# A change to a kernel

A Trainium2 kernel in Tile for eight cores. Each change is traced through the code before it is run; then its result is given, and at the end why.

## The inputs

From the reference program:

~~~python
D_MODEL = 1024
BATCH = 1
SEQ = 1024
DEPTH = 1
CHUNK = 64
EPS = 1e-6
GDN_HEADS = 4
GDN_DK = 128
GDN_DV = 128
GDN_CONV = 4
ATT_HEADS = 8
ATT_DH = 64
ATT_BAND = 9
REL_CLIP = 128
D_FF = 2816
FFN_CONV = 3
KEY_A = GDN_HEADS * GDN_DK
VAL_A = GDN_HEADS * GDN_DV
WIDTH_B = ATT_HEADS * ATT_DH
IN_SIZES = (KEY_A, KEY_A, VAL_A, VAL_A, GDN_HEADS, GDN_HEADS,
            WIDTH_B, WIDTH_B, WIDTH_B, D_MODEL, D_MODEL)
IN_SPLITS = tuple(sum(IN_SIZES[:i + 1]) for i in range(len(IN_SIZES) - 1))
D_IN = sum(IN_SIZES)
CONV_A = 2 * KEY_A + VAL_A
kernel_name = "hybrid_gdn_bandattn_convffn"
_drawn_inputs = setup_float32
def setup_float32(seed: int = 0) -> dict:
    key = jax.random.key(0)
    ks = jax.random.split(key, 20)
    f32 = jnp.float32
    nrm = lambda k, shape, s: jax.random.normal(k, shape, f32) * s
    gain = lambda k, shape: 1.0 + 0.02 * jax.random.normal(k, shape, f32)
    dt = jnp.exp(jax.random.uniform(ks[4], (DEPTH, GDN_HEADS), f32, np.log(1e-3), np.log(1e-1)))
    return {
        "x": nrm(ks[0], (BATCH, SEQ, D_MODEL), 1.0),
        "norm_mix_w": gain(ks[1], (DEPTH, D_MODEL)),
        "w_in": nrm(ks[2], (DEPTH, D_MODEL, D_IN), D_MODEL ** -0.5),
        "conv_qkv_w": nrm(ks[3], (DEPTH, GDN_CONV, CONV_A), GDN_CONV ** -0.5),
        "a_log": jnp.log(jax.random.uniform(ks[5], (DEPTH, GDN_HEADS), f32, 1.0, 16.0)),
        "dt_bias": dt + jnp.log(-jnp.expm1(-dt)),
        "gdn_norm_w": gain(ks[6], (DEPTH, GDN_DV)),
        "w_branch_a": nrm(ks[7], (DEPTH, VAL_A, D_MODEL), VAL_A ** -0.5),
        "w_branch_b": nrm(ks[8], (DEPTH, WIDTH_B, D_MODEL), WIDTH_B ** -0.5),
        "rel_bias": nrm(ks[9], (DEPTH, ATT_HEADS, 2 * REL_CLIP + 1), 0.5),
        "w_out": nrm(ks[10], (DEPTH, D_MODEL, D_MODEL), D_MODEL ** -0.5),
        "norm_ffn_w": gain(ks[11], (DEPTH, D_MODEL)),
        "w_up": nrm(ks[12], (DEPTH, D_MODEL, 2 * D_FF), D_MODEL ** -0.5),
        "conv_ffn_w": nrm(ks[13], (DEPTH, FFN_CONV, 2 * D_FF), FFN_CONV ** -0.5),
        "conv_ffn_b": nrm(ks[14], (DEPTH, 2 * D_FF), 0.02),
        "w_down": nrm(ks[15], (DEPTH, D_FF, D_MODEL), D_FF ** -0.5),
        "norm_final_w": gain(ks[16], (D_MODEL,)),
    }
def setup_float32(seed=0):
    import zlib
    import numpy as np
    out = dict(_drawn_inputs(seed))
    spreads = {}
    factors = {'norm_mix_w': 4.481,
     'gdn_norm_w': 7.719,
     'norm_ffn_w': 13.458,
     'conv_ffn_b': 13.927,
     'norm_final_w': 8.202,
     'rel_bias': 3.069}
    for name, (base, spread) in spreads.items():
        noise = np.random.default_rng([zlib.crc32(name.encode()), seed]).standard_normal(out[name].shape)
        drawn = base * np.exp(spread * noise) if base else spread * noise
        out[name] = __import__('jax').numpy.asarray(drawn.astype(out[name].dtype))
    for name, factor in factors.items():
        out[name] = (out[name] * factor).astype(out[name].dtype)
    return out
def setup_inputs():
    return {k: jnp.asarray(v).astype(jnp.bfloat16) for k, v in setup_float32(0).items()}
~~~

## The kernel

This version passes the check below.

~~~python
import numpy as np
import ml_dtypes
import concourse.bass as bass
from concourse import mybir
BF = mybir.dt.bfloat16
F32 = mybir.dt.float32
ACT = mybir.ActivationFunctionType
ALU = mybir.AluOpType
AX = mybir.AxisListType
GROUPS = [list(range(8))]
EPS = 1e-6
def input_shard_spec():
    return {}
def _constants():
    i = np.arange(128)
    a, b = i[:, None], i[None, :]
    mats = [
        a == b,
        a + b == 127,
        a <= b,
        a > b,
        np.ones((128, 128)),
        (a > b) & (a // 8 == b // 8),
        (a < b) & (a // 8 == b // 8),
    ]
    for s in (8, 16, 32, 64):
        mats.append(((b // s) % 2 == 1) & (a // s == b // s - 1))
    far = np.zeros((128, 384))
    far[0, :] = 1
    far[1, :64] = 1
    cm = np.zeros((128, 128))
    cm[1, 64:] = -30000.0
    neg = -1e30
    mats += [np.where((a > b) & (a // 8 == b // 8), 0, neg), np.where(a <= b, 0, neg), -1.0 * (a <= b)]
    mats += [far, cm]
    return np.concatenate([np.asarray(m, np.float32) for m in mats], axis=1).astype(ml_dtypes.bfloat16)
def kernel(tc, ins, outs):
    nc = tc.nc
    out = outs[0]
    pid = nc.partition_id()
    half = pid % 2
    head = pid // 2
    hoff = half * 512
    consts_np = _constants()
    cdram = nc.inline_tensor(consts_np, name="cmats")
    sel_np = np.zeros((8, 128, 2), np.float32)
    for r in range(8):
        sel_np[r, :, 0] = r % 2
        sel_np[r, :, 1] = r // 2
    seld = nc.inline_tensor(sel_np, name="coresel")
    scratch = nc.dram_tensor("relscratch", [1, 385], BF)
    from contextlib import ExitStack
    with ExitStack() as es:
        cp = es.enter_context(tc.sbuf_pool(name="cp", bufs=1))
        wp = es.enter_context(tc.sbuf_pool(name="wp", bufs=1))
        ps = es.enter_context(tc.psum_pool(name="ps", bufs=1))
        def T(pool, shape, dt, name, **kw):
            return pool.tile(shape, dt, name=name, **kw)
        def gps(shape=(128, 512), dt=F32):
            return ps.tile(list(shape), dt, name="gmm", tag="g", bufs=2)
        def fps(shape=(128, 512), dt=F32):
            return ps.tile(list(shape), dt, name="fmm", tag="f", bufs=1)
        def mps(shape=(128, 512), dt=F32):
            return ps.tile(list(shape), dt, name="pmm", tag="m", bufs=2)
        def dps(shape=(128, 512), dt=F32):
            return ps.tile(list(shape), dt, name="dmm", tag="d", bufs=2)
        def aps(shape=(128, 512), dt=F32):
            return ps.tile(list(shape), dt, name="amm", tag="a", bufs=1)
        def mm(o, l, r, start, stop):
            return nc.tensor.matmul(o, lhsT=l, rhs=r, start=start, stop=stop, skip_group_check=True)
        def after(later, earlier):
            tc.add_manual_dep(later.ins, earlier.ins.name, mybir.DependencyInfo(mybir.DependencyClass.NoSync, mybir.DependencyReason.DATA), reason="issue order")
        def a2a(dst, src, pattern, stream, rep=False):
            with tc.collective(replica_groups=GROUPS, shared_outs=[dst], sems=1, stream=stream) as cc:
                (r,) = cc.sems
                kw = dict(repeat=pattern) if rep else dict(rearrange=pattern)
                inc = cc.remote_dma_broadcast_einops(dst, src, remote_sem=r, **kw)
                cc.wait_inc(r, inc, acquire=[dst])
        nc.scalar.preload_act_table_set("exp_and_others")
        idt = T(cp, [128, 128], BF, "idt")
        ident = idt[:]
        CM = T(cp, [128, consts_np.shape[1] - 128], BF, "cmat")
        anti = CM[:, 0:128]
        mI = CM[:, 128:256]
        mS = CM[:, 256:384]
        ones = CM[:, 384:512]
        bd = CM[:, 512:640]
        bdT = CM[:, 640:768]
        levT = [CM[:, 768 + 128 * i:896 + 128 * i] for i in range(4)]
        ngA = CM[:, 1280:1408]
        ngT = CM[:, 1408:1536]
        nmI = CM[:, 1536:1664]
        far = CM[:, 1664:2048]
        cmb = T(cp, [128, 128], BF, "cmb")
        early = tc.sbuf_pool(name="early", bufs=1)
        ep = early.__enter__()
        xt = T(ep, [128, 1024], BF, "xt")
        xin = ins["x"][0]
        w_in = ins["w_in"][0].rearrange("(k p) c -> p k c", p=128)
        WGm = [T(ep, [128, 8, 128], BF, f"WG{m}") for m in range(4)]
        WAv = T(ep, [128, 8, 72], BF, "WAv")
        vecA = T(cp, [8, 128], BF, "vecA")
        vecB = T(cp, [12, 128], BF, "vecB")
        vecC = T(cp, [1, 128], BF, "vecC")
        vecF = T(cp, [64, 128], BF, "vecF")
        sel = T(cp, [128, 2], F32, "sel")
        hsc = T(cp, [128, 2], BF, "hsc")
        gate_dma = []
        def sdma(out, in_):
            d = nc.sync.dma_start(out=out, in_=in_)
            if gate_dma:
                after(d, gate_dma[0])
            return d
        def load_wg(m, base):
            return sdma(WGm[m][:], w_in[:, :, bass.ds(base + head * 128, 128)])
        sdma(xt[:], xin[bass.ds(pid * 128, 128), :])
        sdma(idt[:], cdram[:, 0:128])
        sdma(vecA[:], ins["norm_mix_w"][0].rearrange("(k p) -> k p", p=128))
        load_wg(1, 512)
        sdma(WAv[:, :, 64:72], w_in[:, :, 2048:2056])
        sdma(WAv[:, :, 0:64], w_in[:, :, bass.ds(2056 + 1024 + pid * 64, 64)])
        for m in (1, 0, 2):
            sdma(vecB[4 * m:4 + 4 * m, :], ins["conv_qkv_w"][0][:, bass.ds(m * 512 + head * 128, 128)])
        sdma(CM[:, 0:512], cdram[:, 128:640])
        sdma(CM[:, 1280:1664], cdram[:, 1408:1792])
        sdma(hsc[:, 0:1], ins["a_log"][0:1, bass.ds(head, 1)].to_broadcast([128, 1]))
        sdma(hsc[:, 1:2], ins["dt_bias"][0:1, bass.ds(head, 1)].to_broadcast([128, 1]))
        sdma(sel[:], seld[bass.ds(pid, 1), :, :].rearrange("o p c -> (o p) c"))
        sdma(vecC[:], ins["gdn_norm_w"][0:1, :])
        nexp = T(cp, [128, 1], F32, "nexp")
        nc.vector.memset(nexp[:], -0.5)
        apc = tc.sbuf_pool(name="ap", bufs=1, side="right")
        apool = apc.__enter__()
        gpc = tc.sbuf_pool(name="gp", bufs=1, side="right")
        gp = gpc.__enter__()
        warm = T(cp, [128, 512], BF, "warm")
        nc.vector.memset(warm[:], 0.0)
        Sg = T(gp, [128, 256], BF, "Sg0")
        nc.vector.memset(Sg[:, 0:128], 0.0)
        qT = T(apool, [128, 1024], BF, "qT")
        kT = T(apool, [128, 1024], BF, "kT")
        vx = T(apool, [128, 8, 128], BF, "vx")
        nc.vector.memset(qT[64:128, :], 0.0)
        nc.vector.memset(kT[64:128, :], 0.0)
        wps = fps()
        for i in range(9):
            mm(wps[:], warm[:, 0:128], warm[:], True, True)
        vcA = T(cp, [128, 8], F32, "vcA")
        vps = dps((128, 8), BF)
        nc.tensor.transpose(vps[:], vecA[:], ident[0:8, 0:8])
        nc.vector.tensor_copy(out=vcA[:], in_=vps[:])
        hTa = [T(ep, [128, 8, 4, 128], BF, f"hTa{q}") for q in range(2)]
        hs = [T(ep, [128, 4, 128], BF, f"hs{q}") for q in range(2)]
        ssq = T(cp, [128, 4], F32, "ssq")
        sqa = T(ep, [128, 512], BF, "sqa")
        sqb = T(ep, [128, 512], BF, "sqb")
        nc.scalar.activation(out=sqa[:], in_=xt[:, 0:512], func=ACT.Square, accum_out=ssq[:, 0:1])
        nc.vector.scalar_tensor_tensor(out=sqb[:], in0=xt[:, 512:1024], scalar=1.0, in1=xt[:, 512:1024], op0=ALU.mult, op1=ALU.mult, accum_out=ssq[:, 1:2])
        nc.gpsimd.tensor_tensor(out=ssq[:, 2:3], in0=ssq[:, 0:1], in1=ssq[:, 1:2], op=ALU.add)
        nc.gpsimd.tensor_scalar(out=ssq[:, 2:3], in0=ssq[:, 2:3], scalar1=1.0 / 1024, scalar2=EPS, op0=ALU.mult, op1=ALU.add)
        nc.gpsimd.tensor_tensor(out=ssq[:, 3:4], in0=ssq[:, 2:3], in1=nexp[:], op=ALU.pow)
        xs = [T(ep, [128, 512], BF, f"xs{q}") for q in range(2)]
        for q in range(2):
            nc.vector.tensor_scalar(out=xs[q][:], in0=xt[:, q * 512:(q + 1) * 512], scalar1=ssq[:, 3:4], scalar2=None, op0=ALU.mult)
            for e in range(2):
                p = (gps if q == 0 else dps)((128, 2, 128), BF)
                for k in range(2):
                    nc.tensor.transpose(p[:, k, :], xs[q][:, (2 * e + k) * 128:(2 * e + k + 1) * 128], ident)
                for k in range(2):
                    kk = 4 * q + 2 * e + k
                    if e == 0:
                        ea0 = nc.scalar.activation(out=hs[q][:, k, :], in_=p[:, k, :], func=ACT.Copy, scale=vcA[:, kk:kk + 1])
                    else:
                        nc.vector.tensor_scalar(out=hs[q][:, 2 + k, :], in0=p[:, k, :], scalar1=vcA[:, kk:kk + 1], scalar2=None, op0=ALU.mult)
            a2a(hTa[q][:].rearrange("p r k c -> p r (k c)"), hs[q][:].rearrange("p k c -> p (k c)"), "R p f -> S p R f", f"h{q}", rep=True)
        def own(k, lo=0, n=4):
            return hTa[k // 4][:, bass.ds(half * 4 + lo, n), k % 4, :]
        nc.vector.tensor_copy(out=WGm[0][0:1, 0, 0:1], in_=hs[1][0:1, 3, 0:1])
        gate_dma.append(load_wg(0, 0))
        load_wg(2, 1024)
        WA = T(ep, [128, 8, 128], BF, "WA")
        for m in range(2):
            sdma(WA[:, :, m * 64:(m + 1) * 64], w_in[:, :, bass.ds(2056 + m * 512 + pid * 64, 64)])
        sdma(CM[:, 512:1280], cdram[:, 640:1408])
        sdma(CM[:, 1664:], cdram[:, 1792:])
        rel = ins["rel_bias"][0]
        sdma(scratch[:, 0:257], rel[bass.ds(pid, 1), :])
        sdma(scratch[:, 257:385].rearrange("o (a b) -> (o a) b", b=1), rel[bass.ds(pid, 1), 256:257].to_broadcast([128, 1]))
        sdma(cmb[:], cdram[:, consts_np.shape[1] - 128:])
        load_wg(3, 1536)
        BT4 = T(cp, [128, 128], BF, "BT4")
        BT3 = T(cp, [128, 128], BF, "BT3")
        def toep(o):
            v = scratch[0:1, o:o + 128]
            return bass.AP(tensor=v.tensor, offset=v.offset, ap=[[1, 128], [1, 128]])
        sdma(BT4[:], toep(1))
        sdma(BT3[:], toep(129))
        sdma(cmb[0:1, :], scratch[0:1, 257:385])
        btm = nc.gpsimd.memset(BT4[0:64, 0:64], -30000.0)
        Wg = T(ep, [128, 8, 256], BF, "Wg")
        for m in range(2):
            sdma(Wg[:, :, m * 128:(m + 1) * 128], w_in[:, :, bass.ds(3592 + m * 1024 + pid * 128, 128)])
        xown = T(wp, [128, 1024], BF, "xown")
        for h in range(2):
            sdma(xown[h * 64:(h + 1) * 64, :], xin[bass.ds(h * 512 + pid * 64, 64), :])
        wbB = T(wp, [128, 4, 1024], BF, "wbB")
        sdma(wbB[:], ins["w_branch_b"][0].rearrange("(k p) c -> p k c", p=128))
        wbA = T(wp, [128, 4, 1024], BF, "wbA")
        sdma(wbA[:], ins["w_branch_a"][0].rearrange("(k p) c -> p k c", p=128))
        wo = T(wp, [128, 8, 1024], BF, "wo")
        sdma(wo[:], ins["w_out"][0].rearrange("(k p) c -> p k c", p=128))
        fr = pid * 352
        wu = T(wp, [128, 8, 704], BF, "wu")
        w_up = ins["w_up"][0].rearrange("(k p) c -> p k c", p=128)
        for g in range(2):
            sdma(wu[:, :, g * 352:(g + 1) * 352], w_up[:, :, bass.ds(g * 2816 + fr, 352)])
        wfin = T(wp, [128, 1024], BF, "wfin")
        sdma(wfin[:], ins["norm_final_w"][:].unsqueeze(0).to_broadcast([128, 1024]))
        nc.vector.memset(vecF[:], 0.0)
        sdma(vecF[32:40, :], ins["norm_ffn_w"][0].rearrange("(k p) -> k p", p=128))
        for g in range(2):
            for j in range(3):
                n = 128 if j < 2 else 96
                r0 = (g * 3 + j) * 4
                sdma(vecF[r0:r0 + 3, 0:n], ins["conv_ffn_w"][0][:, bass.ds(g * 2816 + fr + j * 128, n)])
                sdma(vecF[r0 + 3:r0 + 4, 0:n], ins["conv_ffn_b"][0:1, bass.ds(g * 2816 + fr + j * 128, n)])
        wpt = fps()
        for i in range(10):
            wl = mm(wpt[:], hs[1][:, 0, :], warm[:], True, True)
        nc.vector.memset(vx[:], 0.0)
        vcB = T(cp, [128, 12], F32, "vcB")
        vps = dps((128, 12), BF)
        nc.tensor.transpose(vps[:], vecB[:], ident[0:12, 0:12])
        nc.vector.tensor_copy(out=vcB[:], in_=vps[:])
        dg = [T(cp, [128, 4, 128], BF, f"dg{m}") for m in range(3)]
        for m in (1, 0, 2):
            for i in range(4):
                nc.gpsimd.tensor_scalar(out=dg[m][:, i, :], in0=ident, scalar1=vcB[:, 4 * m + i:4 * m + i + 1], scalar2=1.0, op0=ALU.mult, op1=ALU.mult)
        pk = gps()
        for k in range(8):
            m_ = mm(pk[:].rearrange("p (a b) -> p a b", a=4), WGm[1][:, k, :], own(k), k == 0, k == 7)
            if k == 3:
                for i in range(7):
                    after(mm(wpt[:].rearrange("p (a b) -> p a b", a=4), warm[:, 0:128], hTa[0][:, 0:4, 0, :], True, True), m_)
        pk3 = gps((128, 4))
        for k in range(8):
            mm(pk3[:, 0:3], WGm[1][:, k, :], hTa[k // 4][:, 3, k % 4, 125:128], k == 0, k == 7)
        ab8 = T(gp, [128, 8, 8], F32, "ab")
        for hf in range(2):
            pv = mps((128, 4, 72))
            for c in range(4):
                for k in range(8):
                    m_ = mm(pv[:, c, :], hTa[k // 4][:, hf * 4 + c, k % 4, :], WAv[:, k, :], k == 0, k == 7)
                    if hf == 1 and k == 0 and c == 0:
                        pv1 = m_
            nc.vector.tensor_copy(out=ab8[:, hf * 4:hf * 4 + 4, :], in_=pv[:, :, 64:72])
            nc.vector.tensor_copy(out=vx[:, hf * 4:hf * 4 + 4, bass.ds(half * 64, 64)], in_=pv[:, :, 0:64])
        ea = T(gp, [128, 1], F32, "ea")
        after(nc.scalar.activation(out=ea[:], in_=hsc[:, 0:1], func=ACT.Exp), ea0)
        y = T(gp, [128, 4], F32, "y")
        nc.vector.tensor_tensor(out=y[:], in0=ab8[:, bass.ds(half * 4, 4), bass.ds(head + 4, 1)].squeeze(2), in1=hsc[:, 1:2].to_broadcast([128, 4]), op=ALU.add)
        ny = T(gp, [128, 4], F32, "ny")
        nc.vector.scalar_tensor_tensor(out=ny[:], in0=y[:], scalar=-1.0, in1=y[:], op0=ALU.mult, op1=ALU.min)
        e0 = T(gp, [128, 4], F32, "e0")
        nc.scalar.activation(out=e0[:], in_=ny[:], func=ACT.Exp)
        e1 = T(gp, [128, 4], F32, "e1")
        e1i = nc.scalar.activation(out=e1[:], in_=e0[:], func=ACT.Ln, bias=1.0)
        g = T(gp, [128, 4], F32, "g")
        g0 = nc.vector.scalar_tensor_tensor(out=g[:], in0=y[:], scalar=0.0, in1=e1[:], op0=ALU.max, op1=ALU.add)
        nc.vector.tensor_scalar(out=g[:], in0=g[:], scalar1=ea[:, 0:1], scalar2=-1.0, op0=ALU.mult, op1=ALU.mult)
        eb = T(gp, [128, 4], F32, "eb")
        nc.scalar.activation(out=eb[:], in_=ab8[:, bass.ds(half * 4, 4), bass.ds(head, 1)].squeeze(2), func=ACT.Exp, scale=-1.0)
        nbeta = T(gp, [128, 4], F32, "nbeta")
        nc.vector.tensor_scalar(out=nbeta[:], in0=eb[:], scalar1=-1.0, scalar2=-1.0, op0=ALU.mult, op1=ALU.add)
        nc.vector.reciprocal(out=nbeta[:], in_=nbeta[:])
        gsb = T(gp, [128, 2, 4], BF, "gsb")
        nc.vector.tensor_copy(out=gsb[:, 0, :], in_=g[:])
        gsl = nc.vector.tensor_tensor(out=gsb[:, 1, :], in0=g[:], in1=gsb[:, 0, :], op=ALU.subtract)
        pre = [T(gp, [128, 516], BF, f"pre{m}") for m in range(3)]
        sil = [T(gp, [128, 512], BF, f"sil{m}") for m in range(3)]
        qn = T(gp, [128, 512], BF, "qn")
        kn = T(gp, [128, 512], BF, "kn")
        def proj(m, pf=gps, p=None, p3=None):
            f_ = None
            if p is None:
                p = pf()
                for k in range(8):
                    m_ = mm(p[:].rearrange("p (a b) -> p a b", a=4), WGm[m][:, k, :], own(k), k == 0, k == 7)
                    f_ = f_ or m_
                p3 = pf((128, 4))
                for k in range(8):
                    mm(p3[:, 0:3], WGm[m][:, k, :], hTa[k // 4][:, 3, k % 4, 125:128], k == 0, k == 7)
            nc.scalar.copy(out=pre[m][:, 3:515], in_=p[:])
            nc.vector.tensor_scalar(out=pre[m][:, 0:3], in0=p3[:, 0:3], scalar1=sel[:, 0:1], scalar2=None, op0=ALU.mult)
            return f_
        def conv(m, pf=gps):
            p = pf()
            for j in range(4):
                m_ = mm(p[:], dg[m][:, j, :], pre[m][:, j:j + 512], j == 0, j == 3)
                if j == 0:
                    f_ = m_
            if m == 1:
                after(pv1, m_)
            th = gp.tile([128, 512], F32, name="th", tag="th", bufs=2)
            t_ = nc.scalar.activation(out=th[:], in_=p[:], func=ACT.Tanh, scale=0.5)
            nc.vector.scalar_tensor_tensor(out=sil[m][:], in0=th[:], scalar=1.0, in1=p[:], op0=ALU.add, op1=ALU.mult)
            return t_ if m == 1 else f_
        marks = {}
        def hilo(src, name, split=2):
            t = T(gp, [128, 2, 4], BF, name)
            last = nc.vector.tensor_copy(out=t[:, 0, :], in_=src)
            if split == 2:
                last = nc.vector.tensor_tensor(out=t[:, 1, :], in0=src, in1=t[:, 0, :], op=ALU.subtract)
            marks[name] = last
            return t
        def bcast(t, rhs, split=2, pf=gps):
            pe = pf((128, 4, 128))
            for c in range(4):
                for s in range(split):
                    mm(pe[:, c, :], t[:, s, c:c + 1].to_broadcast([128, 128]), rhs, s == 0, s == split - 1)
            return pe
        def tok_rsqrt(src, eps, name, pf=gps):
            sp = pf((128, 4))
            for c in range(4):
                mm(sp[:, c:c + 1], src[:, c * 128:(c + 1) * 128], ones[:, 0:1], True, True)
            r = T(gp, [128, 4], F32, name)
            nc.vector.tensor_scalar(out=r[:], in0=sp[:], scalar1=eps, scalar2=None, op0=ALU.add)
            marks[name] = nc.gpsimd.tensor_tensor(out=r[:], in0=r[:], in1=nexp[:].to_broadcast([128, 4]), op=ALU.pow)
            return r
        def l2n(m, dst, pf=gps, split=2):
            sq = gp.tile([128, 512], BF, name="sq", tag="sq", bufs=2)
            nc.vector.tensor_tensor(out=sq[:], in0=sil[m][:], in1=sil[m][:], op=ALU.mult)
            r = tok_rsqrt(sq, 4 * EPS, f"rn{m}", pf)
            pe = bcast(hilo(r[:], f"rnb{m}", split), ident, split=split, pf=pf)
            for h in range(2):
                hs = slice(h * 256, (h + 1) * 256)
                marks[f"n{m}{h}"] = nc.vector.tensor_tensor(out=dst[:, hs], in0=sil[m][:, hs], in1=pe[:, 2 * h:2 * h + 2].rearrange("p a b -> p (a b)"), op=ALU.mult)
        def b4(m):
            return m.unsqueeze(1).to_broadcast([128, 4, 128])
        def bc4(ap):
            return ap.unsqueeze(2).to_broadcast([128, 4, 128])
        proj(1, gps, pk, pk3)
        thk = conv(1)
        after(e1i, thk)
        nbs = T(gp, [128, 2, 4], BF, "nbs")
        nc.vector.tensor_copy(out=nbs[:, 0, :], in_=nbeta[:])
        nc.vector.tensor_tensor(out=nbs[:, 1, :], in0=nbeta[:], in1=nbs[:, 0, :], op=ALU.subtract)
        l2n(1, kn, fps)
        after(btm, marks["rn1"])
        after(g0, marks["rnb1"])
        after(marks["n10"], gsl)
        apl = nc.scalar.preload_act_table_set("exp_and_others")
        after(apl, e1i)
        def decay(name, cols, rows, mask):
            pe = gps((128, 4, 128))
            mm(pe[:], ident, b4(mask), True, False)
            for s in range(2):
                mm(pe[:], cols, gsb[:, s, :].unsqueeze(2).to_broadcast([128, 4, 128]), False, False)
                for c in range(4):
                    mm(pe[:, c, :], gsb[:, s, c:c + 1].to_broadcast([128, 128]), rows, False, s == 1)
            d = T(gp, [128, 4, 128], BF, name)
            after(nc.scalar.activation(out=d[:], in_=pe[:], func=ACT.Exp), apl)
            return d
        decA = decay("decA", mI, nmI, ngA)
        decT = decay("decT", nmI, mI, ngT)
        pe = bcast(nbs, ident, pf=dps)
        kb = T(gp, [128, 512], BF, "kb")
        for h in range(2):
            hs = slice(h * 256, (h + 1) * 256)
            kbi = nc.vector.tensor_tensor(out=kb[:, hs], in0=kn[:, hs], in1=pe[:, 2 * h:2 * h + 2].rearrange("p a b -> p (a b)"), op=ALU.mult)
        N1 = [T(gp, [128, 2, 128], BF, f"N1{s}") for s in range(2)]
        N1T = [T(gp, [128, 2, 128], BF, f"N1T{s}") for s in range(2)]
        AnT = T(gp, [128, 4, 128], BF, "AnT")
        p1 = gps((128, 4, 128))
        p2 = gps((128, 4, 128))
        for c in range(4):
            cs = slice(c * 128, (c + 1) * 128)
            mm(p1[:, c, :], kb[:, cs], kn[:, cs], True, True)
            nmm = mm(p2[:, c, :], kn[:, cs], kb[:, cs], True, True)
        def b2(m):
            return m.unsqueeze(1).to_broadcast([128, 2, 128])
        def tri(s, name):
            return gp.tile([128, 2, 128], BF, name=name + str(s), tag=f"tri{s}", bufs=8)
        T1s = []
        for s in range(2):
            ss = slice(2 * s, 2 * s + 2)
            nc.vector.tensor_tensor(out=N1[s][:], in0=p1[:, ss], in1=decA[:, ss], op=ALU.mult)
            nc.vector.tensor_tensor(out=AnT[:, ss], in0=p2[:, ss], in1=decT[:, ss], op=ALU.mult)
            nc.vector.tensor_tensor(out=N1T[s][:], in0=AnT[:, ss], in1=b2(bdT), op=ALU.mult)
            T1, T1T = tri(s, "T1"), tri(s, "T1T")
            nc.vector.tensor_tensor(out=T1[:], in0=N1[s][:], in1=b2(ident), op=ALU.add)
            nc.vector.tensor_tensor(out=T1T[:], in0=N1T[s][:], in1=b2(ident), op=ALU.add)
            T1s.append([T1[:], T1T[:]])
        AM = [T(gp, [128, 4, 128], BF, f"AM{i}") for i in range(4)]
        def mul(s, name, lhsT, rhs, acc=None, dst=None, on=None):
            p = (gps if name[0] != "P" else aps if s == 0 else fps)((128, 2, 128))
            on = ("A" if s == 0 else "V") if on is None else on
            pe_acc = acc is not None and on == "A"
            for c in range(2):
                if pe_acc:
                    mm(p[:, c, :], ident, acc[:, c, :], True, False)
                marks[name + str(s)] = mm(p[:, c, :], lhsT[:, c, :], rhs[:, c, :], not pe_acc, True)
            if dst is None:
                t = tri(s, name)
                dst = t[:]
            if on == "A":
                nc.scalar.copy(out=dst, in_=p[:])
            elif acc is not None:
                nc.vector.tensor_tensor(out=dst, in0=p[:], in1=acc, op=ALU.add)
            else:
                nc.vector.tensor_copy(out=dst, in_=p[:])
            return dst
        st = []
        n2 = []
        for s in range(2):
            n2.append((mul(s, "N2", N1T[s][:], N1[s][:], on="A"), mul(s, "N2T", N1[s][:], N1T[s][:], on="V" if s else "A")))
            st.append(T1s[s])
        for i in range(4):
            nc.gpsimd.tensor_tensor(out=AM[i][:], in0=AnT[:], in1=b4(levT[i]), op=ALU.mult)
        n4 = []
        for s in range(2):
            n4.append(mul(s, "N4T", n2[s][0], n2[s][1]))
            a, b = st[s]
            st[s] = [mul(s, "T2", n2[s][1], a, acc=a), mul(s, "T2T", a, n2[s][1], acc=b, on="V")]
        for s in range(2):
            a, b = st[s]
            st[s] = [mul(s, "T4", n4[s], a, acc=a), mul(s, "T4T", a, n4[s], acc=b, on="A" if s else "V")]
        TnT = T(gp, [128, 4, 128], BF, "Tfin")
        for li in range(4):
            pm = []
            for s in range(2):
                pm.append(mul(s, f"P{li}", AM[li][:, 2 * s:2 * s + 2], st[s][0]))
            for s in range(2):
                a, b = st[s]
                na = mul(s, f"Ta{li}", b, pm[s], acc=a) if li < 3 else None
                nb_ = mul(s, f"TaT{li}", pm[s], b, acc=b, on="A" if s else "V", dst=None if li < 3 else TnT[:, 2 * s:2 * s + 2])
                st[s] = [na, nb_]
        after(proj(0, dps), nmm)
        proj(2, dps)
        after(conv(0, dps), marks["N2T1"])
        after(conv(2, dps), marks["T2T1"])
        dcp = dps((128, 3, 4))
        for idx, w in enumerate((mI, mS, ones)):
            for s in range(2):
                mm(dcp[:, idx, :], w, gsb[:, s, :], s == 0, s == 1)
        dcol = T(gp, [128, 3, 4], F32, "dcol")
        nc.scalar.activation(out=dcol[:], in_=dcp[:], func=ACT.Exp)
        bcol = T(gp, [128, 2, 4], F32, "bcol")
        nc.vector.scalar_tensor_tensor(out=bcol[:, 0, :], in0=nbeta[:], scalar=-1.0, in1=dcol[:, 0, :], op0=ALU.mult, op1=ALU.mult)
        nc.vector.tensor_scalar(out=bcol[:, 1, :], in0=nbeta[:], scalar1=-0.5, scalar2=None, op0=ALU.mult)
        pe = bcast(gsb, mI, pf=dps)
        gamB = T(gp, [128, 512], BF, "gamB")
        nc.scalar.activation(out=gamB[:], in_=pe[:].rearrange("p a b -> p (a b)"), func=ACT.Exp)
        kt = dps((128, 4, 128), BF)
        for c in range(4):
            nc.tensor.transpose(kt[:, c, :], kn[:, c * 128:(c + 1) * 128], ident)
        kbg = T(gp, [128, 4, 128], BF, "kbg")
        kd = T(gp, [128, 4, 128], BF, "kd")
        vb = T(gp, [128, 4, 128], BF, "vb")
        nc.vector.tensor_tensor(out=kbg[:], in0=kt[:], in1=bc4(bcol[:, 0, :]), op=ALU.mult)
        nc.vector.tensor_tensor(out=kd[:], in0=kt[:], in1=bc4(dcol[:, 1, :]), op=ALU.mult)
        vt = dps((128, 4, 128), BF)
        for c in range(4):
            nc.tensor.transpose(vt[:, c, :], sil[2][:, c * 128:(c + 1) * 128], ident)
        nc.vector.tensor_tensor(out=vb[:], in0=vt[:], in1=bc4(bcol[:, 1, :]), op=ALU.mult)
        l2n(0, qn, dps, split=1)
        PT = T(gp, [128, 4, 128], BF, "PT")
        p = dps((128, 4, 128))
        for c in range(4):
            mm(p[:, c, :], kn[:, c * 128:(c + 1) * 128], qn[:, c * 128:(c + 1) * 128], True, True)
        nc.vector.tensor_tensor(out=PT[:], in0=p[:], in1=decT[:], op=ALU.mult)
        qg = T(gp, [128, 512], BF, "qg")
        nc.vector.tensor_tensor(out=qg[:], in0=qn[:], in1=gamB[:], op=ALU.mult)
        for hf in range(2):
            p = mps()
            for k in range(8):
                m_ = mm(p[:].rearrange("p (a b) -> p a b", a=4), WA[:, k, 0:128], hTa[k // 4][:, hf * 4:hf * 4 + 4, k % 4, :], k == 0, k == 7)
                if k == 0 and hf == 1:
                    after(m_, marks["T4T1"])
            nc.scalar.mul(out=qT[0:64, hf * 512:(hf + 1) * 512], in_=p[0:64, :], mul=0.125)
            nc.scalar.copy(out=kT[0:64, hf * 512:(hf + 1) * 512], in_=p[64:128, :])
        wTn = T(gp, [128, 4, 128], BF, "wTn")
        p = gps((128, 4, 128))
        for c in range(4):
            mm(p[:, c, :], kbg[:, c, :], TnT[:, c, :], True, True)
        nc.scalar.mul(out=wTn[:], in_=p[:], mul=-1.0)
        nc.gpsimd.tensor_copy(out=Sg[:, 128:256], in_=ident)
        Ss = [Sg]
        us = []
        for c in range(4):
            p = gps((128, 256))
            mm(p[:, 0:128], TnT[:, c, :], vb[:, c, :], True, False)
            mm(p[:, 0:128], wTn[:, c, :], Ss[c][:, 0:128], False, True)
            mm(p[:, 128:256], wTn[:, c, :], Ss[c][:, 128:256], True, True)
            u = T(gp, [128, 256], BF, f"u{c}")
            nc.scalar.copy(out=u[:], in_=p[:])
            us.append(u)
            d = gps((128, 256))
            mm(d[:], kd[:, c, :], u[:], True, True)
            Sn = T(gp, [128, 256], BF, f"Sg{c+1}")
            nc.vector.scalar_tensor_tensor(out=Sn[:], in0=Ss[c][:], scalar=dcol[:, 2, c:c + 1], in1=d[:], op0=ALU.mult, op1=ALU.add)
            Ss.append(Sn)
        vcC = T(cp, [128, 1], F32, "vcC")
        vps = fps((128, 1), BF)
        nc.tensor.transpose(vps[:], vecC[:], ident[0:1, 0:1])
        nc.vector.tensor_copy(out=vcC[:], in_=vps[:])
        p = fps()
        for k in range(8):
            mm(p[:].rearrange("p (a b) -> p a b", a=4), WGm[3][:, k, :], own(k), k == 0, k == 7)
        zs = T(gp, [128, 512], BF, "zs")
        th = gp.tile([128, 512], F32, name="th", tag="th", bufs=2)
        nc.scalar.activation(out=th[:], in_=p[:], func=ACT.Tanh, scale=0.5)
        nc.vector.scalar_tensor_tensor(out=zs[:], in0=th[:], scalar=1.0, in1=p[:], op0=ALU.add, op1=ALU.mult)
        nc.vector.tensor_scalar(out=zs[:], in0=zs[:], scalar1=vcC[:], scalar2=0.5 * float(np.sqrt(128.0)), op0=ALU.mult, op1=ALU.mult)
        Sall = T(gp, [128, 8, 128], BF, "Sall")
        a2a(Sall[:], Ss[4][:, 0:128], "R p f -> S p R f", "state", rep=True)
        oH = T(gp, [128, 512], BF, "oH")
        ph = gps()
        for c in range(4):
            cs = slice(c * 128, (c + 1) * 128)
            mm(ph[:, cs], Ss[c][:, 128:256], qg[:, cs], True, False)
            mm(ph[:, cs], us[c][:, 128:256], PT[:, c, :], False, True)
        nc.scalar.copy(out=oH[:], in_=ph[:])
        Sin = T(gp, [128, 128], BF, "Sin")
        sini = nc.vector.tensor_scalar(out=Sin[:], in0=Sall[:, bass.ds(head * 2, 1), :].squeeze(1), scalar1=sel[:, 0:1], scalar2=None, op0=ALU.mult)
        oT = gps()
        for c in range(4):
            cs = slice(c * 128, (c + 1) * 128)
            mm(oT[:, cs], Ss[c][:, 0:128], qg[:, cs], True, False)
            mm(oT[:, cs], us[c][:, 0:128], PT[:, c, :], False, False)
            oTl = mm(oT[:, cs], Sin[:], oH[:, cs], False, True)
        sqo = T(gp, [128, 512], BF, "sqo")
        sqi = nc.scalar.activation(out=sqo[:], in_=oT[:], func=ACT.Square)
        oz = T(gp, [128, 512], F32, "oz")
        ozi = nc.vector.tensor_tensor(out=oz[:], in0=oT[:], in1=zs[:], op=ALU.mult)
        ro = tok_rsqrt(sqo, 16384 * EPS, "ro")
        pe = bcast(hilo(ro[:], "rob", 1), ident, split=1)
        oa = T(gp, [128, 512], BF, "oa")
        oai = nc.vector.tensor_tensor(out=oa[:], in0=oz[:], in1=pe[:].rearrange("p a b -> p (a b)"), op=ALU.mult)
        oar = T(apool, [128, 8, 64], BF, "oar")
        a2a(oar[:], oa[:].rearrange("p (s c) -> p s c", s=8), "R p S f -> S p R f", "oa")
        gts = [T(apool, [128, 8, 2, 64], BF, f"gts{i}") for i in range(2)]
        grx = [T(apool, [128, 8, 2, 64], BF, f"grx{i}") for i in range(2)]
        def gate(gi, hf):
            p = fps()
            for k in range(8):
                m_ = mm(p[:].rearrange("p (a b) -> p a b", a=4), Wg[:, k, gi * 128:(gi + 1) * 128], hTa[k // 4][:, hf * 4:hf * 4 + 4, k % 4, :], k == 0, k == 7)
                if k == 0 and gi > 0:
                    after(m_, oTl)
            nc.scalar.activation(out=gts[gi][:, :, hf, :], in_=p[:].rearrange("p (s c) -> p s c", s=8), func=ACT.Tanh, scale=0.5)
        obT = T(apool, [128, 1024], BF, "obT")
        nms = []
        TS = 4
        for t in range(8):
            nb = min(t, 4) + 1
            b0 = 5 - nb
            qs = qT[:, t * 128:(t + 1) * 128]
            nm = apool.tile([128, 3], F32, name="nm", tag="nm", bufs=3)
            rs = apool.tile([128, 3], F32, name="rs", tag="rs", bufs=3)
            Pb = apool.tile([128, 640], BF, name="Pb", tag="Pb", bufs=2)
            dd = dps((128, 2, 128))
            po = dd[:, 1, :]
            parts = [(slice(512, 640), None)]
            if nb > 1:
                S = mps()
                kx = t - 4 + b0
                mm(S[:, b0 * 128:512], qs, kT[:, kx * 128:t * 128], True, False)
                if b0 < 3:
                    mm(S[:, b0 * 128:384], cmb[:], far[:, b0 * 128:384], False, False)
                mm(S[:, 384:512], BT3[:], anti, False, True)
                parts.append((slice(b0 * 128, 512), S))
            Sd = dd[:, 0, :]
            m_ = mm(Sd, qs, kT[:, t * 128:(t + 1) * 128], True, False)
            if t == TS:
                after(m_, oTl)
            mm(Sd, BT4[:], anti, False, True)
            srcs = [Sd] + ([S[:, b0 * 128:512]] if nb > 1 else [])
            for i, (sl, _) in enumerate(parts):
                nms.append(nc.vector.tensor_reduce(out=nm[:, i:i + 1], in_=srcs[i], axis=AX.X, op=ALU.max, negate=True))
            if nb > 1:
                nc.vector.tensor_tensor(out=nm[:, 2:3], in0=nm[:, 0:1], in1=nm[:, 1:2], op=ALU.min)
            if t == TS:
                after(nms[-1], sini)
                after(nms[-2], sini)
            mx = nm[:, 2:3] if nb > 1 else nm[:, 0:1]
            for i, (sl, _) in enumerate(parts):
                e_ = nc.scalar.activation(out=Pb[:, sl], in_=srcs[i], func=ACT.Exp, bias=mx, accum_out=rs[:, i:i + 1])
                if t == TS:
                    after(e_, sqi)
            rr = apool.tile([128, 1], F32, name="rr", tag="rr", bufs=3)
            if nb > 1:
                nc.vector.tensor_tensor(out=rs[:, 2:3], in0=rs[:, 0:1], in1=rs[:, 1:2], op=ALU.add)
            nc.vector.reciprocal(out=rr[:], in_=rs[:, 2:3] if nb > 1 else rs[:, 0:1])
            Pn = apool.tile([128, 640], BF, name="Pn", tag="Pn", bufs=2)
            v_ = nc.vector.tensor_scalar(out=Pn[:, b0 * 128:640], in0=Pb[:, b0 * 128:640], scalar1=rr[:], scalar2=None, op0=ALU.mult)
            if t == TS - 1:
                after(v_, sini)
            tp = aps((128, 640), BF)
            for b in range(b0, 5):
                nc.tensor.transpose(tp[:, b * 128:(b + 1) * 128], Pn[:, b * 128:(b + 1) * 128], ident)
            PTs = apool.tile([128, 640], BF, name="PTs", tag="PTs", bufs=2)
            nc.vector.tensor_copy(out=PTs[:, b0 * 128:640], in_=tp[:, b0 * 128:640])
            for b in range(b0, 5):
                mm(po, vx[:, t - 4 + b, :], PTs[:, b * 128:(b + 1) * 128], b == b0, b == 4)
            nc.scalar.copy(out=obT[:, t * 128:(t + 1) * 128], in_=po)
        obr = T(apool, [128, 8, 2, 64], BF, "obr")
        a2a(obr[:], obT[:].rearrange("p (h s c) -> p h s c", h=2, s=8), "R p h S c -> S p R h c", "ob")
        t1s = []
        oa4 = oar[:].rearrange("p (j two) c -> p j (two c)", two=2)
        for gi in range(2):
            for hf in range(2):
                gate(gi, hf)
            a2a(grx[gi][:].rearrange("p r h c -> p r (h c)"), gts[gi][:].rearrange("p s h c -> p s (h c)"), "R p S f -> S p R f", f"gates{gi}")
        for q in range(2):
            pa = gps((128, 4, 128))
            for ct in range(4):
                col = (q * 4 + ct) * 128
                for j in range(4):
                    mm(pa[:, ct, :], wbA[:, j, col:col + 128], oa4[:, j, :], j == 0, j == 3)
            ga = grx[0][:, q * 4:q * 4 + 4].rearrange("p r h c -> p r (h c)")
            t1 = T(apool, [128, 4, 128], F32, f"t1{q}")
            nc.vector.scalar_tensor_tensor(out=t1[:], in0=ga, scalar=1.0, in1=pa[:], op0=ALU.add, op1=ALU.mult)
            t1s.append(t1)
        vc = T(cp, [128, 64], F32, "vc")
        vps = fps((128, 64), BF)
        nc.tensor.transpose(vps[:], vecF[:], ident[0:64, 0:64])
        nc.vector.tensor_copy(out=vc[:], in_=vps[:])
        early.__exit__(None, None, None)
        wdp = es.enter_context(tc.sbuf_pool(name="wdp", bufs=1, reuse_waits="tile"))
        wd = [T(wdp, [128, 8, 1024], BF, f"wd{j}") for j in range(3)]
        gpc.__exit__(None, None, None)
        mp = es.enter_context(tc.sbuf_pool(name="mp", bufs=1, reuse_waits="tile"))
        obs = T(mp, [128, 4, 128], BF, "obs")
        ob2 = obr[:].rearrange("p (j two) h c -> p j two (h c)", two=2)
        nc.vector.tensor_tensor(out=obs[:], in0=ob2[:, :, 0, :], in1=ob2[:, :, 1, :], op=ALU.add)
        mixT = [T(mp, [128, 4, 128], BF, f"mixT{q}") for q in range(2)]
        for q in range(2):
            pb = mps((128, 4, 128))
            for ct in range(4):
                col = (q * 4 + ct) * 128
                for j in range(4):
                    mm(pb[:, ct, :], wbB[:, j, col:col + 128], obs[:, j, :], j == 0, j == 3)
            gb = grx[1][:, q * 4:q * 4 + 4].rearrange("p r h c -> p r (h c)")
            t2 = mp.tile([128, 4, 128], F32, name="t2", tag="t2", bufs=2)
            nc.vector.scalar_tensor_tensor(out=t2[:], in0=gb, scalar=1.0, in1=pb[:], op0=ALU.add, op1=ALU.mult)
            nc.vector.tensor_tensor(out=mixT[q][:], in0=t1s[q][:], in1=t2[:], op=ALU.add)
        x1 = T(mp, [128, 1024], F32, "x1")
        ss2 = T(mp, [128, 8], F32, "ss2")
        junk = T(mp, [128, 1024], BF, "junk")
        px = [dps(), dps()]
        for q in range(2):
            for n in range(2):
                for k in range(4):
                    mm(px[n][:], mixT[q][:, k, :], wo[:, q * 4 + k, n * 512:(n + 1) * 512], q == 0 and k == 0, q == 1 and k == 3)
        for n in range(2):
            sl = slice(n * 512, (n + 1) * 512)
            nc.vector.scalar_tensor_tensor(out=x1[:, sl], in0=px[n][:], scalar=0.5, in1=xown[:, sl], op0=ALU.mult, op1=ALU.add)
            nc.scalar.activation(out=junk[:, sl], in_=x1[:, sl], func=ACT.Square, accum_out=ss2[:, n:n + 1])
        def rstd2(o, a, b):
            nc.gpsimd.tensor_tensor(out=o, in0=a, in1=b, op=ALU.add)
            nc.gpsimd.tensor_scalar(out=o, in0=o, scalar1=1.0 / 1024, scalar2=EPS, op0=ALU.mult, op1=ALU.add)
            nc.gpsimd.tensor_tensor(out=o, in0=o, in1=nexp[:], op=ALU.pow)
        rstd2(ss2[:, 2:3], ss2[:, 0:1], ss2[:, 1:2])
        h2 = [T(mp, [128, 512], BF, f"h2{n}") for n in range(2)]
        hp = aps((128, 8, 128), BF)
        for n in range(2):
            sl = slice(n * 512, (n + 1) * 512)
            nc.vector.tensor_scalar(out=h2[n][:], in0=x1[:, sl], scalar1=ss2[:, 2:3], scalar2=None, op0=ALU.mult)
            for k in range(4):
                nc.tensor.transpose(hp[:, n * 4 + k, :], h2[n][:, k * 128:(k + 1) * 128], ident)
        h2t = [T(mp, [128, 8, 64], BF, f"h2t{h}") for h in range(2)]
        apc.__exit__(None, None, None)
        late = es.enter_context(tc.sbuf_pool(name="late", bufs=1, side="right", reuse_waits="tile"))
        h2a = [late.tile([128, 8, 8, 64], BF, name=f"h2a{h}", tag=f"big{h}", bufs=1) for h in range(2)]
        for h in range(2):
            nc.vector.tensor_tensor(out=h2t[h][:], in0=hp[:, :, h * 64:(h + 1) * 64], in1=vc[:, 32:40].unsqueeze(2).to_broadcast([128, 8, 64]), op=ALU.mult)
            a2a(h2a[h][:].rearrange("p r k c -> p r (k c)"), h2t[h][:].rearrange("p k c -> p (k c)"), "R p f -> S p R f", f"h2{h}", rep=True)
        w_down = ins["w_down"][0].rearrange("(r q) c -> q r c", q=352)
        for j in range(3):
            n = 128 if j < 2 else 96
            for rr in range(0, 8, 4):
                nc.gpsimd.tensor_copy(out=wd[j][0:1, rr:rr + 1, 0:1], in_=h2a[1][0:1, 0:1, 0, 0:1])
                nc.sync.dma_start(out=wd[j][0:n, rr:rr + 4], in_=w_down[j * 128:j * 128 + n, rr:rr + 4])
        ub = [[T(late, [128, 1026], BF, f"ub{g}{j}") for j in range(3)] for g in range(2)]
        for g in range(2):
            for j in range(3):
                nc.gpsimd.memset(ub[g][j][:, 0:2], 0.0)
        act = [T(late, [128, 1024], BF, f"act{j}") for j in range(3)]
        arx = [T(late, [128, 8, 2, 64], BF, f"arx{j}") for j in range(3)]
        def up_tile(h, j):
            n = 128 if j < 2 else 96
            cv = []
            o = h * 512
            for g in range(2):
                u = ub[g][j]
                base = (g * 3 + j) * 4
                p = (gps if g == 0 else dps)()
                for k in range(8):
                    mm(p[0:n, :], wu[:, k, g * 352 + j * 128:g * 352 + j * 128 + n], h2a[h][:, :, k, :], k == 0, k == 7)
                nc.scalar.copy(out=u[0:n, 2 + o:2 + o + 512], in_=p[0:n, :])
                a = late.tile([128, 512], BF, name="cva", tag=f"cva{g}", bufs=2)
                b = late.tile([128, 512], BF, name="cvb", tag="cvb", bufs=2)
                c = late.tile([128, 512], BF, name="cvc", tag="cvc", bufs=2)
                nc.vector.tensor_scalar(out=a[0:n], in0=u[0:n, 2 + o:514 + o], scalar1=vc[0:n, base + 2:base + 3], scalar2=vc[0:n, base + 3:base + 4], op0=ALU.mult, op1=ALU.add)
                nc.vector.tensor_scalar(out=b[0:n], in0=u[0:n, 1 + o:513 + o], scalar1=vc[0:n, base + 1:base + 2], scalar2=None, op0=ALU.mult)
                nc.vector.tensor_scalar(out=c[0:n], in0=u[0:n, o:512 + o], scalar1=vc[0:n, base:base + 1], scalar2=None, op0=ALU.mult)
                nc.vector.tensor_tensor(out=a[0:n], in0=a[0:n], in1=b[0:n], op=ALU.add)
                nc.vector.tensor_tensor(out=a[0:n], in0=a[0:n], in1=c[0:n], op=ALU.add)
                cv.append(a)
            th = late.tile([128, 512], BF, name="tg", tag="tg", bufs=2)
            nc.scalar.activation(out=th[0:n], in_=cv[0][0:n], func=ACT.Tanh, scale=0.5)
            sg = late.tile([128, 512], BF, name="sgt", tag="sgt", bufs=2)
            nc.vector.scalar_tensor_tensor(out=sg[0:n], in0=th[0:n], scalar=1.0, in1=cv[0][0:n], op0=ALU.add, op1=ALU.mult)
            nc.vector.scalar_tensor_tensor(out=act[j][0:n, o:o + 512], in0=sg[0:n], scalar=0.5, in1=cv[1][0:n], op0=ALU.mult, op1=ALU.mult)
        PD = [mps(), mps()]
        def down_tile(j):
            n = 128 if j < 2 else 96
            for nn in range(2):
                for r in range(8):
                    mm(PD[nn][:], arx[j][0:n, r].rearrange("p h c -> p (h c)"), wd[j][0:n, r, nn * 512:(nn + 1) * 512], j == 0 and r == 0, j == 2 and r == 7)
        for j in range(3):
            up_tile(0, j)
        for j in range(3):
            n = 128 if j < 2 else 96
            up_tile(1, j)
            a2a(arx[j][0:n], act[j][0:n, :].rearrange("p (h s c) -> p h s c", h=2, s=8), "R p h S c -> S p R h c", f"act{j}")
        for j in range(3):
            down_tile(j)
        x3 = T(late, [128, 1024], F32, "x3")
        ss3 = T(late, [128, 8], F32, "ss3")
        for n in range(2):
            sl = slice(n * 512, (n + 1) * 512)
            nc.vector.tensor_tensor(out=x3[:, sl], in0=PD[n][:], in1=x1[:, sl], op=ALU.add)
            nc.scalar.activation(out=junk[:, sl], in_=x3[:, sl], func=ACT.Square, accum_out=ss3[:, n:n + 1])
        rstd2(ss3[:, 2:3], ss3[:, 0:1], ss3[:, 1:2])
        xo = [T(late, [128, 512], BF, f"xo{n}") for n in range(2)]
        xall = [late.tile([128, 8, 512], BF, name=f"xall{n}", tag=f"big{n}", bufs=1) for n in range(2)]
        ov = out[0].rearrange("(h r c) d -> h c r d", h=2, r=8)
        for n in range(2):
            sl = slice(n * 512, (n + 1) * 512)
            nc.vector.scalar_tensor_tensor(out=xo[n][:], in0=x3[:, sl], scalar=ss3[:, 2:3], in1=wfin[:, sl], op0=ALU.mult, op1=ALU.mult)
            a2a(xall[n][:], xo[n][:], "R p f -> S p R f", f"fin{n}", rep=True)
            for h in range(2):
                nc.sync.dma_start(out=ov[h, :, :, sl], in_=xall[n][h * 64:(h + 1) * 64])
~~~

## The check

Each version is built for the chip and then run in the instruction-level simulator with its race detector on. The run must end, and the outputs must be finite and agree with the reference within bounds. A version can fail by a data race, a semaphore race, a deadlock, NaN or inf, wrong values, a read of memory that it has not written, or a refusal by the build. The simulator fills memory that was never written with NaN and refuses most reads of bytes that still belong to an earlier tile. Tile gives a tile its slot at its first write; tiles of one tag take their slots in the order in which the code first writes them, while other ready work may be reordered; a deadlock over slots is found when the kernel is built.

## Change 1, to the kernel above

~~~diff
--- before.py
+++ after.py
@@ -545,10 +545,18 @@
             p = fps()
             for k in range(8):
                 m_ = mm(p[:].rearrange("p (a b) -> p a b", a=4), Wg[:, k, gi * 128:(gi + 1) * 128], hTa[k // 4][:, hf * 4:hf * 4 + 4, k % 4, :], k == 0, k == 7)
-                if k == 0 and gi > 0:
-                    after(m_, oTl)
+                if k == 0:
+                    f_ = m_
+                    if gi > 0:
+                        after(m_, oTl)
             nc.scalar.activation(out=gts[gi][:, :, hf, :], in_=p[:].rearrange("p (s c) -> p s c", s=8), func=ACT.Tanh, scale=0.5)
+            return f_
         obT = T(apool, [128, 1024], BF, "obT")
+        obr = []
+        obh = T(apool, [128, 2, 4, 64], BF, "obh")
+        def obsum(h):
+            o2 = obr[h][:].rearrange("p (j two) c -> p j two c", two=2)
+            return nc.vector.tensor_tensor(out=obh[:, h], in0=o2[:, :, 0, :], in1=o2[:, :, 1, :], op=ALU.add)
         nms = []
         TS = 4
         for t in range(8):
@@ -578,7 +586,10 @@
             for i, (sl, _) in enumerate(parts):
                 nms.append(nc.vector.tensor_reduce(out=nm[:, i:i + 1], in_=srcs[i], axis=AX.X, op=ALU.max, negate=True))
             if nb > 1:
-                nc.vector.tensor_tensor(out=nm[:, 2:3], in0=nm[:, 0:1], in1=nm[:, 1:2], op=ALU.min)
+                v_ = nc.vector.tensor_tensor(out=nm[:, 2:3], in0=nm[:, 0:1], in1=nm[:, 1:2], op=ALU.min)
+                if t == TS:
+                    after(marks["rob"], v_)
+                nmin = v_
             if t == TS:
                 after(nms[-1], sini)
                 after(nms[-2], sini)
@@ -603,24 +614,36 @@
             for b in range(b0, 5):
                 mm(po, vx[:, t - 4 + b, :], PTs[:, b * 128:(b + 1) * 128], b == b0, b == 4)
             nc.scalar.copy(out=obT[:, t * 128:(t + 1) * 128], in_=po)
-        obr = T(apool, [128, 8, 2, 64], BF, "obr")
-        a2a(obr[:], obT[:].rearrange("p (h s c) -> p h s c", h=2, s=8), "R p h S c -> S p R h c", "ob")
+            if t % 4 == 3:
+                ov_ = T(apool, [128, 8, 64], BF, f"obr{t // 4}")
+                a2a(ov_[:], obT[:, t // 4 * 512:t // 4 * 512 + 512].rearrange("p (s c) -> p s c", s=8), "R p S c -> S p R c", f"ob{t // 4}")
+                obr.append(ov_)
         t1s = []
         oa4 = oar[:].rearrange("p (j two) c -> p j (two c)", two=2)
         for gi in range(2):
             for hf in range(2):
-                gate(gi, hf)
+                g11 = gate(gi, hf)
             a2a(grx[gi][:].rearrange("p r h c -> p r (h c)"), gts[gi][:].rearrange("p s h c -> p s (h c)"), "R p S f -> S p R f", f"gates{gi}")
         for q in range(2):
             pa = gps((128, 4, 128))
             for ct in range(4):
                 col = (q * 4 + ct) * 128
                 for j in range(4):
-                    mm(pa[:, ct, :], wbA[:, j, col:col + 128], oa4[:, j, :], j == 0, j == 3)
+                    lastpa = mm(pa[:, ct, :], wbA[:, j, col:col + 128], oa4[:, j, :], j == 0, j == 3)
             ga = grx[0][:, q * 4:q * 4 + 4].rearrange("p r h c -> p r (h c)")
             t1 = T(apool, [128, 4, 128], F32, f"t1{q}")
             nc.vector.scalar_tensor_tensor(out=t1[:], in0=ga, scalar=1.0, in1=pa[:], op0=ALU.add, op1=ALU.mult)
             t1s.append(t1)
+        after(g11, lastpa)
+        obsum(0)
+        pbs = []
+        for q in range(2):
+            pb = mps((128, 4, 128))
+            pbs.append(pb)
+            for ct in range(4):
+                col = (q * 4 + ct) * 128
+                for j in range(4):
+                    lastpa = mm(pb[:, ct, 0:64], wbB[:, j, col:col + 128], obh[:, 0, j, :], j == 0, j == 3)
         vc = T(cp, [128, 64], F32, "vc")
         vps = fps((128, 64), BF)
         nc.tensor.transpose(vps[:], vecF[:], ident[0:64, 0:64])
@@ -630,19 +653,18 @@
         wd = [T(wdp, [128, 8, 1024], BF, f"wd{j}") for j in range(3)]
         gpc.__exit__(None, None, None)
         mp = es.enter_context(tc.sbuf_pool(name="mp", bufs=1, reuse_waits="tile"))
-        obs = T(mp, [128, 4, 128], BF, "obs")
-        ob2 = obr[:].rearrange("p (j two) h c -> p j two (h c)", two=2)
-        nc.vector.tensor_tensor(out=obs[:], in0=ob2[:, :, 0, :], in1=ob2[:, :, 1, :], op=ALU.add)
+        for i in range(9):
+            after(mm(wpt[:], warm[:, 0:128], warm[:], True, True), lastpa)
+        obsum(1)
         mixT = [T(mp, [128, 4, 128], BF, f"mixT{q}") for q in range(2)]
         for q in range(2):
-            pb = mps((128, 4, 128))
             for ct in range(4):
                 col = (q * 4 + ct) * 128
                 for j in range(4):
-                    mm(pb[:, ct, :], wbB[:, j, col:col + 128], obs[:, j, :], j == 0, j == 3)
+                    mm(pbs[q][:, ct, 64:128], wbB[:, j, col:col + 128], obh[:, 1, j, :], j == 0, j == 3)
             gb = grx[1][:, q * 4:q * 4 + 4].rearrange("p r h c -> p r (h c)")
             t2 = mp.tile([128, 4, 128], F32, name="t2", tag="t2", bufs=2)
-            nc.vector.scalar_tensor_tensor(out=t2[:], in0=gb, scalar=1.0, in1=pb[:], op0=ALU.add, op1=ALU.mult)
+            nc.vector.scalar_tensor_tensor(out=t2[:], in0=gb, scalar=1.0, in1=pbs[q][:], op0=ALU.add, op1=ALU.mult)
             nc.vector.tensor_tensor(out=mixT[q][:], in0=t1s[q][:], in1=t2[:], op=ALU.add)
         x1 = T(mp, [128, 1024], F32, "x1")
         ss2 = T(mp, [128, 8], F32, "ss2")
@@ -675,6 +697,8 @@
         for h in range(2):
             nc.vector.tensor_tensor(out=h2t[h][:], in0=hp[:, :, h * 64:(h + 1) * 64], in1=vc[:, 32:40].unsqueeze(2).to_broadcast([128, 8, 64]), op=ALU.mult)
             a2a(h2a[h][:].rearrange("p r k c -> p r (k c)"), h2t[h][:].rearrange("p k c -> p (k c)"), "R p f -> S p R f", f"h2{h}", rep=True)
+        for i in range(9):
+            mm(wpt[:], warm[:, 0:128], h2t[0][:].rearrange("p k c -> p (k c)"), True, True)
         w_down = ins["w_down"][0].rearrange("(r q) c -> q r c", q=352)
         for j in range(3):
             n = 128 if j < 2 else 96
~~~

### Trace

1. The diff, in order.
 - `gate` records its first matmul in `f_` and returns it. PSUM tag `f`.
 - `obr` becomes a list. A new `obh` [128,2,4,64] BF sits in `apool`, and `obsum(h)` adds pairs of source ranks on VectorE.
 - At t == 4, `after(marks["rob"], v_)` is added. `nmin` is set and not used in the printed lines.
 - The single `ob` exchange becomes two, `ob0` after t = 3 and `ob1` after t = 7, into `obr0` and `obr1` [128,8,64].
 - `g11` and `lastpa` are recorded, with `after(g11, lastpa)`. `obsum(0)` and the first-half wbB matmuls go into columns 0:64 of two `mps` tiles.
 - `obs` is removed. Nine matmuls into `wpt` are added, ordered after `lastpa`; then come `obsum(1)` and matmuls into columns 64:128.
 - After the `h2` exchanges, nine matmuls into `wpt` are added with rhs `h2t[0]`.

2. `gate` returning `f_`. `f_` is bound at k == 0 on every call, and the `gi > 0` edge to `oTl` is kept. `g11` ends as the first matmul of `gate(1, 1)`. No access is altered by this hunk.

3. `after(marks["rob"], v_)`: can it close a cycle? `marks["rob"]` is the VectorE copy in `hilo(ro[:], "rob", 1)`. `v_` at t = 4 is the min of `nm`, fed by two reductions over `Sd` and `S`, which are ordered after `sini`, and the `Sd` matmul is ordered after `oTl`. The producers of `sini` are `Sall` and `sel`; those of `oTl` include `Sin`, `oH` and `us`. None descends from `rob`. The slots wanted are a `d` slot (freed by `dd` of t = 2), an `m` slot and an `nm` slot (nm of t = 1). Tile t = 3 waits only for `sini`, through its `Pn`. The edge runs backwards against the text but stays acyclic.

4. Indices of the split exchange. Previously obT column h*512 + s*64 + c went to rank s as (R, h, c). For t = 3, `t // 4 * 512` is 0, giving columns 0:512; for t = 7 it is 512, giving columns 512:1024. Each slice rearranged as (s c) is 8 by 64, and the destination is p, R, c. `obsum(h)` splits R into j by two and sums to [128,4,64], which is the shape of `obh[:, h]`. Both inputs start at partition 0. The sum per (j, h, c) equals the old `obs`. `obsum(0)` runs after the loop has appended both entries, so `obr[0]` and `obr[1]` exist. Both halves of `obh` are written before their matmul reads.

5. Two halves of one bank. `pb` is 128 x 4 x 128 fp32, so 2 KiB: one bank. Question: do the start flags of the second half harm the first? The Trainium skill's PSUM page states that `first_mm` clears the bits of the whole bank on the written quadrants but leaves the data. Each column group (ct, half) runs j = 0 to 3 before the next begins, so for ct = 1, half 0, the group of ct = 0 is already complete. The first-half values remain as data, the second half writes other columns, and `t2` reads the whole bank after both. The values match the old ones.

6. `after(g11, lastpa)`. At that line `lastpa` is the last `pa` matmul, of q = 1. It needs `wbA`, `oar` and a `g` slot. The two `pa` tiles fill the two `g` slots once the earlier users are finished, and neither waits for `gate(1, 1)`: `t1` reads `grx[0]`, fed by gate 0 only. No cycle here.

7. Space. `obr0` plus `obr1` is 2 KiB per partition, the same as the old `obr`; `obh` is 1 KiB, replacing `obs`, though in another pool. Growth is small.

8. The `wpt` matmuls: which tile is `wpt`, and is its slot still free for it? The only printed definition is `wpt = fps()` before the ten matmuls `wl = mm(wpt[:], hs[1][:, 0, :], ...)`. `fps` is `tag="f", bufs=1`: one slot, one bank. The tags add up to g 2 + f 1 + m 2 + d 2 + a 1 = 8 banks, so there is no spare bank. The first `f` tile is `wps`, the second `wpt`. Before the change the last accessor of `wpt` was the block of seven matmuls at k == 3 of the `pk` loop; its release followed those, and the next `f` tile took the slot.

9. The order of `f` tiles after `wpt`. `l2n(1, kn, fps)` makes `sp` (the third `f` tile) and then `pe` (the fourth). The `P{li}` tiles for s = 1, the vcC `vps`, the WGm[3] projection `p`, four gate tiles and the vecF `vps` follow. All are first written after `wpt` in tag order, and each needs the one slot. Tile releases a tile after all of its accessors, wherever they stand in the text. With the change, the accessors of `wpt` include nine matmuls ordered after the last first-half `pb` matmul and nine that read `h2t[0]`.

10. Following the dependence for the third `f` tile. `sp` in `tok_rsqrt` cannot be written until `wpt` is released. `kn` needs `rn1`, which comes from `sp`. `kb`, `N1`, `TnT`, `us`, `oT` and `oa` come from `kn`; `oar` from `oa`; `pa` and `t1` from `oar`; `mixT` from `t1s`; `px`, `x1`, `h2` and `hp` from `mixT`; `h2t[0]` from `hp`. The late `wpt` matmuls read `h2t[0]`. So `sp` waits for the release, the release waits for these matmuls, and they wait for `sp`.

11. Is there a way out, such as a second slot or a retaken one? `bufs=1` gives none. A shorter cycle stands beside it: `h2t[0]` multiplies by `vc[:, 32:40]`, `vc` is copied from the vecF `vps = fps((128, 64), BF)`, and that tile needs the same slot. Either cycle holds on every schedule, since all links are data or slot dependences and none is a priority choice. The NoSync edges are not needed for it.

12. Legality of those matmuls otherwise: `warm[:, 0:128]` is a bf16 stationary operand, `h2t[0]` flattened is 512 columns, and the output is one bank. Nothing else there is refused. `h2t[0]` is written before it is read.

13. Weighing. The attention split, the half-bank accumulation and the edges close cleanly. The late writes to `wpt` keep the only `f` bank occupied from the start of the kernel until after `h2t`, while about a dozen `f` tiles must pass through it to produce `h2t`. The scheduler should find no instruction it can place once the `f` queue reaches `sp`, so a slot deadlock at build is forecast.

Verdict before the run: it deadlocks (chance of passing: 3 in 100).

### Result

The version deadlocked.

~~~text
concourse.bass_interp.DeadlockException: Deadlock detected!
Tile fmm_441 (needed by I-442, InstMatmult from kernel.py::70) is waiting for a slot of tag 'f' of pool 'ps' (bufs=1); all of that tag's slots are held by fmm_270.
If the tiles on a line above must be live at the same time, raise bufs= for their tag or give some of them another tag.
Core 0, ins I-238, InstMemset from kernel.py::199 deadlocked waiting for instruction I-448, InstTensorTensor from kernel.py::328 to start in instruction I-238
Core 0, ins I-408, InstTensorScalarPtr from kernel.py::269 deadlocked waiting for instruction I-451, InstTensorTensor from kernel.py::313 to start in instruction I-408
Core 0, ins I-409, InstTensorScalarPtr from kernel.py::270 deadlocked waiting for instruction I-408, InstTensorScalarPtr from kernel.py::269 to complete in instruction I-409
Core 0, ins I-416, InstTensorCopy from kernel.py::277 deadlocked waiting for instruction I-409, InstTensorScalarPtr from kernel.py::270 to complete in instruction I-416
Core 0, ins I-417, InstTensorTensor from kernel.py::278 deadlocked waiting for instruction I-416, InstTensorCopy from kernel.py::277 to complete in instruction I-417
Core 0, ins I-417, InstTensorTensor from kernel.py::278 deadlocked waiting for instruction I-409, InstTensorScalarPtr from kernel.py::270 to complete in instruction I-417
Core 0, ins I-443, InstMatmult from kernel.py::70 deadlocked waiting for instruction I-442, InstMatmult from kernel.py::70 to start in instruction I-443
Core 0, ins I-444, InstMatmult from kernel.py::70 deadlocked waiting for instruction I-442, InstMatmult from kernel.py::70 to start in instruction I-444
Core 0, ins I-445, InstMatmult from kernel.py::70 deadlocked waiting for instruction
~~~

## Trying a fix

Steps 8 to 11 found it: the late writes of change 1 keep `wpt`, evidently fmm_270, in the single slot of tag 'f'. Tile fmm_441, written by I-442, is then `sp` of `l2n(1, kn, fps)`. The late matmuls need a tile of their own, after the vecF `vps`.

~~~diff
--- before.py
+++ after.py
@@ -654,4 +654,5 @@
         gpc.__exit__(None, None, None)
         mp = es.enter_context(tc.sbuf_pool(name="mp", bufs=1, reuse_waits="tile"))
+        wpt = fps()
         for i in range(9):
             after(mm(wpt[:], warm[:, 0:128], warm[:], True, True), lastpa)
~~~

The old `wpt` ends with the `pk` loop, so `sp` gets its slot. The new tile is the last of tag 'f' and waits only for the copy into `vc`; both late loops write it and no later `fps` call follows. PSUM stays at 8 banks. Remaining risks are a fault hidden by the first one: the split `ob` exchange or the order of `g11` after `lastpa`. Their traced dependences close, so passing is likely. Chance of passing: 87 in 100.

The patched version passed the check.

The run confirms that a fresh tile for the late matmuls removes the cycle and that no hidden fault stops the check; the patched version was not run on a chip. The patch cures the fault and gives up no part of the change. "waits only for the copy into `vc`" holds for the slot alone: the first nine matmuls also follow `lastpa`, and the next nine read `h2t[0]`. The line could also stand anywhere between the vecF `vps` and the first late loop.

## Why change 1 failed

The rule is that a tile gives its slot back only after all its accessors, wherever they stand in the code; it comes from Tile's description, and the message shows the slot held. Before the change the last accessors of `wpt` were the seven matmuls at k == 3 of the `pk` loop, which need nothing from a later `f` tile, so the one slot was handed on.

On a chip. The build stops while the instructions are being ordered, so no program exists and nothing reaches a chip.

The trace in hindsight. The forecast of a deadlock was right. Steps 8 to 10 decided it. Recounted: 2 + 1 + 2 + 2 + 1 = 8 banks; 13 `f` tiles follow `wpt` up to the vecF `vps`, against "about a dozen". Step 13 has the bank occupied "from the start of the kernel"; `wps` holds the slot first, so `wpt` keeps it only from its own first write. The shorter cycle of step 11, through `vc`, also stands in the code, though the message names the earlier stall. The patched version keeps the split exchange, the half-bank accumulation and the edges to `rob` and `g11`, so the closings of steps 3 to 6 hold in the simulator.

To carry over. When a change adds a late read or write of a tile first written earlier, list the tiles of the same tag first written in between and check, against `bufs`, whether the late access depends on one that can get no slot while the earlier tile keeps its own.
